# A change to a kernel

A Trainium2 kernel in raw Bass. Each change is traced through the code before it is run; then its result is given, and at the end why.

## The inputs

From the reference program:

~~~python
D_MODEL = 1024
BATCH = 1
SEQ = 512
DEPTH = 1
DEC_BATCH = 1
DEC_SEQ = 512
PAST_LEN = 128
GRID_W = 64
ROPE_THETA = 10000.0
Q_BLOCK = 128
RMS_EPS = 1e-6
GQA_HEADS = 8
GQA_KV_HEADS = 2
GQA_HEAD_DIM = 64
MLA_HEADS = 8
MLA_Q_LORA = 256
MLA_KV_LORA = 128
MLA_NOPE = 64
MLA_ROPE = 32
MLA_V = 64
D_GQA_OUT = GQA_HEADS * GQA_HEAD_DIM
D_MLA_OUT = MLA_HEADS * MLA_V
D_MIX = D_GQA_OUT + D_MLA_OUT
IN_SPLITS = (
    GQA_HEADS * GQA_HEAD_DIM,
    GQA_KV_HEADS * GQA_HEAD_DIM,
    GQA_KV_HEADS * GQA_HEAD_DIM,
    MLA_Q_LORA,
    MLA_KV_LORA,
    MLA_ROPE,
)
D_IN = sum(IN_SPLITS)
N_EXPERTS = 16
CAPACITY_FACTOR = 2
D_FF_EXPERT = 1024
kernel_name = "hybrid_gqa_mla_ec_moe_encoder"
_drawn_inputs = setup_inputs
def setup_inputs(seed: int = 0) -> dict:
    key = jax.random.key(seed)
    ks = jax.random.split(key, 24)
    f32 = jnp.float32
    def nrm(k, shape, fan_in):
        return jax.random.normal(k, shape, f32) * (fan_in ** -0.5)
    def gain(k, n):
        return 1.0 + 0.02 * jax.random.normal(k, (n,), f32)
    return {
        'x_prompt': jax.random.normal(ks[0], (BATCH, SEQ, D_MODEL), f32),
        'x_sample': jax.random.normal(ks[1], (DEC_BATCH, DEC_SEQ, D_MODEL), f32),
        'norm_attn': gain(ks[2], D_MODEL),
        'w_in': nrm(ks[3], (D_MODEL, D_IN), D_MODEL),
        'gqa_q_norm': gain(ks[4], GQA_HEAD_DIM),
        'gqa_k_norm': gain(ks[5], GQA_HEAD_DIM),
        'mla_q_a_norm': gain(ks[6], MLA_Q_LORA),
        'mla_w_uq': nrm(ks[7], (MLA_Q_LORA, MLA_HEADS * (MLA_NOPE + MLA_ROPE)), MLA_Q_LORA),
        'mla_q_nope_norm': gain(ks[8], MLA_NOPE),
        'mla_q_pe_norm': gain(ks[9], MLA_ROPE),
        'mla_kv_a_norm': gain(ks[10], MLA_KV_LORA),
        'mla_w_ukv': nrm(ks[11], (MLA_KV_LORA, MLA_HEADS * (MLA_NOPE + MLA_V)), MLA_KV_LORA),
        'mla_k_nope_norm': gain(ks[12], MLA_NOPE),
        'mla_k_pe_norm': gain(ks[13], MLA_ROPE),
        'out_norm_a': gain(ks[14], D_GQA_OUT),
        'out_norm_b': gain(ks[15], D_MLA_OUT),
        'w_o': nrm(ks[16], (D_MIX, D_MODEL), D_MIX),
        'norm_ffn': gain(ks[17], D_MODEL),
        'w_router': nrm(ks[18], (D_MODEL, N_EXPERTS), D_MODEL),
        'w_gate': nrm(ks[19], (N_EXPERTS, D_MODEL, D_FF_EXPERT), D_MODEL),
        'w_up': nrm(ks[20], (N_EXPERTS, D_MODEL, D_FF_EXPERT), D_MODEL),
        'w_down': nrm(ks[21], (N_EXPERTS, D_FF_EXPERT, D_MODEL), D_FF_EXPERT),
    }
def setup_inputs(seed=0):
    import zlib
    import numpy as np
    out = dict(_drawn_inputs(seed))
    spreads = {}
    factors = {'gqa_q_norm': 4.338,
     'gqa_k_norm': 3.893,
     'mla_q_a_norm': 3.763,
     'mla_q_nope_norm': 4.543,
     'mla_q_pe_norm': 6.606,
     'mla_k_nope_norm': 4.623,
     'mla_k_pe_norm': 7.026,
     'out_norm_a': 4.165,
     'out_norm_b': 4.308,
     'norm_ffn': 4.272}
    for name, (base, spread) in spreads.items():
        noise = np.random.default_rng([zlib.crc32(name.encode()), seed]).standard_normal(out[name].shape)
        drawn = base * np.exp(spread * noise) if base else spread * noise
        out[name] = __import__('jax').numpy.asarray(drawn.astype(out[name].dtype))
    for name, factor in factors.items():
        out[name] = (out[name] * factor).astype(out[name].dtype)
    return out
~~~

## The kernel

This version passes the check below. Parts that the changes do not touch are left out, as marked.

~~~python
from contextlib import ExitStack
import numpy as np
import concourse.bass as bass
from concourse import mybir
F32 = mybir.dt.float32
F32R = mybir.dt.float32r
U32 = mybir.dt.uint32
ALU = mybir.AluOpType
ACT = mybir.ActivationFunctionType
AX = mybir.AxisListType
P = 128
BANK = 512
EPS = 1e-6
SETS, SEQ, D = 2, 512, 1024
GRID_W, ROPE_THETA = 64, 10000.0
TS = SEQ // P
T = SETS * TS
KD = D // P
QH, KVH, HD = 8, 2, 64
MH, Q_LORA, KV_LORA, NOPE, PE_D, VD = 8, 256, 128, 64, 32, 64
QK = NOPE + PE_D
C_K = QH * HD
C_V = C_K + KVH * HD
C_CQ = C_V + KVH * HD
# ... lines 25 to 32 left out
EXPERTS, FF = 16, 1024
CAP = 2 * SEQ // EXPERTS
# ... lines 35 to 68 left out
class Steps:
    def __init__(self, engine, sem):
        self.engine, self.sem, self.n = engine, sem, 0
    def did(self, instruction):
        instruction.then_inc(self.sem, 1)
        self.n += 1
    def wait(self):
        self.engine.wait_ge(self.sem, self.n)
def build(nc, a, out):
# ... lines 78 to 81 left out
    h2_dram = nc.dram_tensor("h2", [T * P, D], F32).ap()
    h2_rows = h2_dram.rearrange("(t p) d -> t p d", p=P)
    with ExitStack() as ctx:
        sb = lambda name, shape, dt=F32: ctx.enter_context(nc.sbuf_tensor(name, shape, dt))
        ps = ctx.enter_context(nc.psum_tensor("ps", [P, 8, BANK], F32))
# ... lines 87 to 89 left out
        k["ident"] = sb("ident", [P, P])
# ... lines 91 to 99 left out
        k["gates"] = sb("gates", [EXPERTS, SETS * CAP])
        k["idx8"] = sb("idx8", [EXPERTS, SETS * CAP], U32)
# ... lines 102 to 176 left out
        wo["h2"] = [om3(f"h2_{i}", [P, D]) for i in range(2)]
        wo["gffn"] = om3("gffn", [P, D])
        wo["sq"] = om3("sqo", [P, D])
        wo["wr"] = om3("wr", [P, KD, EXPERTS])
        wo["small"] = om3("smallo", [P, 128])
        assert om3.at <= weights_at, (om3.at - weights_at)
# ... lines 183 to 185 left out
        assert mm.at <= temps_at
# ... lines 187 to 189 left out
        moe["xe"] = mm("xe", [P, D])
# ... lines 191 to 196 left out
        moe["y"] = mm("y", [P, D])
        moe["gT"] = mm("gT", [P, EXPERTS])
        moe["idxf"] = mm("idxf", [EXPERTS, SETS * CAP])
        moe["idxT"] = mm("idxT", [P, EXPERTS], U32)
        moe["take"] = mm("take", [P, 1], U32)
        moe["give"] = mm("give", [P, 1], U32)
        assert mm.at <= end, (mm.at, end)
# ... lines 204 to 211 left out
def project(nc, s, a, x_dram, k, tp, w, pj, q_rows, kv_rows, w_raw, uq_raw, ukv_raw, ps, banks, o_stored):
    first = s == 0
    x, xhi, xlo, chi, clo, sq, ra, small = (tp[n] for n in ("x", "xhi", "xlo", "chi", "clo", "sq", "ra", "small"))
    ssx, rx = small[:, 0:TS], small[:, TS:2 * TS]
    ssa, rsa = small[:, 8:8 + STATS], small[:, 24:24 + STATS]
    ssk, rsk = small[:, 40:40 + MH], small[:, 48:48 + MH]
    ssb, rsb = small[:, 56:56 + 2 * MH], small[:, 72:72 + 2 * MH]
# ... lines 219 to 222 left out
    with Phase(nc, s) as phase:
# ... lines 224 to 238 left out
        with nc.Block() as block:
            @block.sync
            def _(sp):
                sp.dma_start(x[0][:], x_dram[TS * s]).then_inc(x_loaded[0], 16)
                if first:
                    sp.wait_ge(rows_set, 1)
                    for row, name, n in ((G_ATTN, "norm_attn", D), (G_QA, "mla_q_a_norm", Q_LORA),
                                         (G_KVA, "mla_kv_a_norm", KV_LORA), (G_OUT, "out_norm_a", C_K),
                                         (G_OUT + C_K // P, "out_norm_b", MH * VD)):
# ... lines 248 to 260 left out
            def _(pool):
                steps = Steps(pool, psteps)
                if first:
# ... lines 264 to 266 left out
                    at = 0
                    for name, n in (("gqa_q_norm", HD), ("gqa_k_norm", HD), ("mla_q_pe_norm", PE_D), ("mla_k_pe_norm", PE_D)):
                        pool.dma_start(tp["gb"][:, at:at + n], a[name].partition_broadcast(P)).then_inc(tables_loaded, 16)
                        at += n
                    steps.did(pool.memset(k["minus_half"][:], -0.5))
                    steps.did(pool.memset(k["ident"][:], 0.0))
                    steps.wait()
                    pool.affine_select(out=k["ident"][:], in_=k["ident"][:], compare_op=ALU.not_equal, fill=1.0,
                                       base=0, pattern=[[-1, P]], channel_multiplier=1).then_inc(ident_ready, 1)
                    pool.wait_ge(const_loaded, 16)
                def inverse_root(dst, src, done):
                    steps.did(pool.tensor_scalar(src, src, 1.0, EPS, ALU.mult, ALU.add))
                    steps.wait()
                    pool.tensor_tensor(dst, src, k["minus_half"][:, 0:src.shape[1]], ALU.pow).then_inc(done, 1)
                def mean(src, at):
                    steps.did(pool.tensor_tensor(src, src, k["invn"][:, at:at + src.shape[1]], ALU.mult))
                    steps.wait()
                def x_norm(t):
                    pool.wait_ge(ssx_done, t + 1)
                    steps.did(pool.tensor_scalar(ssx[:, t:t + 1], ssx[:, t:t + 1], 1.0 / D, EPS, ALU.mult, ALU.add))
                    steps.wait()
# ... lines 288 to 290 left out
                for t in range(TS + 2):
                    if t >= 2:
                        pool.wait_ge(stat_k, t - 1)
                        mean(ssk, 0)
                        inverse_root(rsk, ssk, rk_done)
                        pool.wait_ge(stat_b, t - 1)
                        mean(ssb, STATS)
                        inverse_root(rsb, ssb, rb_done)
                    if t < TS:
                        pool.wait_ge(stat_a, t + 1)
                        mean(ssa, 0)
                        inverse_root(rsa, ssa, ra_done)
# ... lines 303 to 305 left out
            def _(pe):
                if first:
                    pe.wait_ge(ident_ready, 1)
                    pe.wait_ge(gains_loaded, 7 * 16)
                    pe.transpose(ps[:, 5, 0:G_ROWS], tp["grow"][:], k["ident"][0:G_ROWS, 0:G_ROWS]).then_inc(gt_ready, 1)
                def x_transposes(t):
# ... lines 312 to 314 left out
                    for b in range(2):
                        for i in range(4):
                            c = 4 * b + i
                            last = pe.transpose(xt_ps[b][:, i * P:(i + 1) * P], x[t % 2][:, c * P:(c + 1) * P], k["ident"][:])
                        last.then_inc(xt_ready, 1)
                x_transposes(0)
                x_transposes(1)
                for t in range(TS + 2):
                    if t >= 2:
# ... lines 324 to 327 left out
                        for n in range(2):
                            cols = slice(n * BANK, (n + 1) * BANK)
                            pe.matmul(u_ps[:, cols], chi[:, 2, :], w["ukvhi"][:, cols], start=True, stop=False)
                            pe.matmul(u_ps[:, cols], chi[:, 2, :], w["ukvlo"][:, cols], start=False, stop=False)
                            last = pe.matmul(u_ps[:, cols], clo[:, 2, :], w["ukvhi"][:, cols], start=False, stop=True)
                        last.then_inc(ukv_done, 1)
                    if t < TS:
                        if t:
                            pe.wait_ge(pj_done, 2 * t)
                        for c in range(KD):
# ... lines 338 to 340 left out
                            for lhs, rhs in ((xhi[t % 2], "whi"), (xhi[t % 2], "wlo"), (xlo[t % 2], "whi")):
                                for lo, up in chunks:
                                    last = pe.matmul(pj_ps[:, lo:up], lhs[:, c, :], w[rhs][:, c, lo:up],
                                                     start=(c == 0 and rhs == "whi" and lhs is xhi[t % 2]),
                                                     stop=(c == KD - 1 and lhs is xlo[t % 2]))
                        last.then_inc(proj_done, 1)
                    if 1 <= t <= TS:
# ... lines 348 to 353 left out
                        for i in range(3):
                            last = pe.transpose(c_ps[:, i * P:(i + 1) * P], pj[:, u, C_CQ + i * P:C_CQ + (i + 1) * P], k["ident"][:])
                        last.then_inc(ct_ready, 1)
                    if t + 2 < TS:
                        x_transposes(t + 2)
                    if 1 <= t <= TS:
# ... lines 360 to 365 left out
                        for n in range(2):
                            dst = u_ps[:, n * BANK:n * BANK + half]
                            for i in range(2):
                                for lhs, rhs in ((chi, "uqhi"), (chi, "uqlo"), (clo, "uqhi")):
                                    last = pe.matmul(dst, lhs[:, i, :], w[rhs][:, i, n * half:(n + 1) * half],
                                                     start=(i == 0 and rhs == "uqhi" and lhs is chi), stop=(i == 1 and lhs is clo))
                        last.then_inc(uq_done, 1)
            @block.scalar
            def _(act):
# ... lines 375 to 385 left out
                def x_high(t):
# ... lines 387 to 398 left out
                    act.activation(sq[:, 0:D], x[t % 2][:], ACT.Square, accum_out=ssx[:, t:t + 1]).then_inc(ssx_done, 1)
# ... lines 400 to 403 left out
                for t in range(TS + 2):
# ... lines 405 to 415 left out
                    if t < TS:
# ... lines 417 to 427 left out
                        act.activation(sq[:], pj_ps, ACT.Square, scale=rx[:, t:t + 1]).then_inc(pj_done, 1)
# ... lines 429 to 436 left out
            def _(dve):
# ... lines 438 to 440 left out
                def rotate(rows_ap, heads, rot, tab_ap, tmp):
# ... lines 442 to 444 left out
                    for b in range(2):
                        for i in range(2):
                            steps.did(dve.tensor_tensor(tv[:, :, i, b, :], v[:, :, i, 1 - b, :],
                                                        sin[:, i, b, :].unsqueeze(1).to_broadcast([P, heads, rot // 4]), ALU.mult))
                    steps.wait()
                    steps.did(dve.tensor_tensor(rows_ap, rows_ap, tab_ap[:, 0, :].unsqueeze(1).to_broadcast([P, heads, rot]), ALU.mult))
                    steps.wait()
                    return dve.tensor_tensor(rows_ap, rows_ap, tmp.rearrange("p (h c) -> p h c", h=heads), ALU.add)
                def split_weights():
                    for i in range(KD):
                        dve.wait_ge(whi_done, i + 1)
                        dve.scalar_tensor_tensor(out=w["wlo"][:, i, :], in0=w_raw[:, i, :], scalar=k["gcol"][:, G_ATTN + i:G_ATTN + i + 1],
                                                 in1=w["whi"][:, i, :].bitcast(F32), op0=ALU.mult, op1=ALU.subtract).then_inc(wlo_done, 1)
                    for i in range(2):
                        dve.wait_ge(whi_done, KD + 1 + i)
                        dve.scalar_tensor_tensor(out=w["uqlo"][:, i, :], in0=uq_raw[:, i, :], scalar=k["gcol"][:, G_QA + i:G_QA + i + 1],
                                                 in1=w["uqhi"][:, i, :].bitcast(F32), op0=ALU.mult, op1=ALU.subtract).then_inc(wlo_done, 1)
                    dve.wait_ge(whi_done, KD + 3)
                    dve.scalar_tensor_tensor(out=w["ukvlo"][:], in0=ukv_raw[:], scalar=k["gcol"][:, G_KVA:G_KVA + 1],
                                             in1=w["ukvhi"][:].bitcast(F32), op0=ALU.mult, op1=ALU.subtract).then_inc(wlo_done, 1)
                def tables():
                    dve.wait_ge(tables_loaded, 5 * 16)
                    at = 0
                    for name, rot, c0 in (("gq", HD, 0), ("gk", HD, 0), ("gqp", PE_D, 2 * HD), ("gkp", PE_D, 2 * HD)):
                        g = tp["gb"][:, at:at + rot]
                        gv = g.rearrange("p (a b q) -> p a b q", a=2, b=2)
                        at += rot
                        cos, sin = k["tab"][:, :, c0:c0 + rot], k["tab"][:, :, c0 + rot:c0 + 2 * rot]
                        steps.did(dve.tensor_tensor(k[name][:, :, 0, :], cos, g.unsqueeze(1).to_broadcast([P, TS, rot]), ALU.mult))
                        sv = sin.rearrange("p i (a b q) -> p i a b q", a=2, b=2)
                        ov = k[name][:, :, 1, :].rearrange("p i (a b q) -> p i a b q", a=2, b=2)
                        for i in range(2):
                            for b in range(2):
                                steps.did(dve.tensor_tensor(ov[:, :, i, b, :], sv[:, :, i, b, :],
                                                            gv[:, i, 1 - b, :].unsqueeze(1).to_broadcast([P, TS, rot // 4]), ALU.mult))
                    steps.wait()
                if first:
# ... lines 482 to 484 left out
                    dve.tensor_scalar(k["gcol"][:, G_QN:G_QN + 1], k["gcol"][:, G_QN:G_QN + 1], float(QK) ** -0.5, None,
                                      ALU.mult).then_inc(gcol_ready, 1)
                def x_low(t):
                    for b in range(2):
                        dve.wait_ge(xhi_done, 2 * t + b + 1)
                        cols = slice(4 * b, 4 * b + 4)
                        dve.tensor_tensor(xlo[t % 2][:, cols, :], xt_ps[b].rearrange("p (a c) -> p a c", a=4),
                                          xhi[t % 2][:, cols, :].bitcast(F32), ALU.subtract).then_inc(xlo_done, 1)
# ... lines 493 to 497 left out
                for t in range(TS + 2):
                    if t >= 2:
# ... lines 500 to 506 left out
                        steps.wait()
                        steps.did(dve.tensor_tensor(tmp, kn, kn, ALU.mult))
                        steps.wait()
                        dve.tensor_reduce(ssk, tmp, AX.X, ALU.add).then_inc(stat_k, 1)
                        steps.did(dve.tensor_copy(kv_rows[:, u, :, NOPE:QK],
# ... lines 512 to 515 left out
                        steps.did(dve.tensor_tensor(tmp, q[:, :, 0:NOPE], q[:, :, 0:NOPE], ALU.mult))
                        steps.wait()
                        steps.did(dve.tensor_reduce(ssb[:, 0:MH], tmp, AX.X, ALU.add))
                        steps.wait()
                        tmp2 = ra[:, 0:MH * PE_D].rearrange("p (h c) -> p h c", h=MH)
                        steps.did(dve.tensor_tensor(tmp2, q[:, :, NOPE:QK], q[:, :, NOPE:QK], ALU.mult))
                        steps.wait()
                        dve.tensor_reduce(ssb[:, MH:2 * MH], tmp2, AX.X, ALU.add).then_inc(stat_b, 1)
                    if 1 <= t <= TS:
                        u = t - 1
                        dve.wait_ge(chi_done, u + 1)
                        dve.tensor_tensor(clo[:], c_ps.rearrange("p (a c) -> p a c", a=3), chi[:].bitcast(F32),
                                          ALU.subtract).then_inc(clo_done, 1)
                    if t < TS:
# ... lines 530 to 532 left out
                        steps.did(dve.tensor_reduce(ssa[:, heads:heads + 1], sq[:, C_CQ:C_CKV], AX.X, ALU.add))
                        steps.did(dve.tensor_reduce(ssa[:, heads + 1:heads + 2], sq[:, C_CKV:C_KPE], AX.X, ALU.add))
                        steps.did(dve.tensor_reduce(ssa[:, heads + 2:heads + 3], sq[:, C_KPE:D_IN], AX.X, ALU.add))
                        dve.tensor_reduce(ssa[:, 0:heads], sq[:, 0:C_V].rearrange("p (h c) -> p h c", h=heads),
                                          AX.X, ALU.add).then_inc(stat_a, 1)
# ... lines 538 to 540 left out
                        steps.did(dve.tensor_scalar(row[:, C_CKV:C_KPE], row[:, C_CKV:C_KPE], rsa[:, heads + 1:heads + 2], None, ALU.mult))
                        dve.tensor_scalar(row[:, C_CQ:C_CKV], row[:, C_CQ:C_CKV], rsa[:, heads:heads + 1], None, ALU.mult).then_inc(c_normed, 1)
                        steps.did(dve.tensor_scalar(row[:, C_KPE:D_IN], row[:, C_KPE:D_IN], rsa[:, heads + 2:heads + 3], None, ALU.mult))
                        qk = row[:, 0:C_V].rearrange("p (h c) -> p h c", h=heads)
                        steps.did(dve.tensor_tensor(qk, qk, broadcast(rsa[:, 0:heads], heads, HD), ALU.mult))
                        steps.wait()
                        kpe = row[:, C_KPE:D_IN].rearrange("p (h c) -> p h c", h=1)
                        steps.did(rotate(kpe, 1, PE_D, k["gkp"][:, t], ra[:, 0:PE_D]))
                        steps.wait()
                        steps.did(rotate(qk[:, 0:QH], QH, HD, k["gq"][:, t], ra[:, 0:C_K]))
                        steps.did(rotate(qk[:, QH:], KVH, HD, k["gk"][:, t], ra[:, C_K:C_V]))
                        steps.wait()
                    if t >= 2:
# ... lines 554 to 557 left out
                        steps.did(dve.tensor_tensor(kn, kn, broadcast(rsk, MH, NOPE), ALU.mult))
                        dve.wait_ge(rb_done, u + 1)
                        steps.did(dve.tensor_tensor(q[:, :, 0:NOPE], q[:, :, 0:NOPE], broadcast(rsb[:, 0:MH], MH, NOPE), ALU.mult))
                        steps.did(dve.tensor_tensor(q[:, :, NOPE:QK], q[:, :, NOPE:QK], broadcast(rsb[:, MH:2 * MH], MH, PE_D), ALU.mult))
                        steps.wait()
                        steps.did(rotate(q[:, :, NOPE:QK], MH, PE_D, k["gqp"][:, u], ra[:, 0:MH * PE_D]))
                        steps.wait()
def attend(nc, s, a, k, att, wo, pj, q_rows, kv_rows, ps, banks, o_rows, o_stored, wo_loaded):
# ... lines 566 to 581 left out
    S_BANKS, T_BANKS, OT_BANK, O_BANK, PREP = (0, 1, 2), (3, 4), 5, 6, 7
    PAIRS = NU // 2
    pthi, ptlo, ot, otv = (att[n] for n in ("pthi", "ptlo", "ot", "otv"))
    with Phase(nc, s) as phase:
# ... lines 586 to 592 left out
        with nc.Block() as block:
# ... lines 594 to 598 left out
            def pair_cols(u):
                return slice(u % 2 * P, (u % 2 + 1) * P)
            @block.sync
            def _(sp):
# ... lines 603 to 607 left out
                sp.dma_start(o_rows[TS * s:TS * (s + 1)].rearrange("t p d -> p t d"), pj[:, :, 0:D]).then_inc(o_stored, 16)
            @block.tensor
            def _(pe):
                def prepare(kind, h):
# ... lines 612 to 614 left out
                    for i in range(TS):
                        if h < QH:
                            c = h * HD if kind == "q" else C_K + h // GROUP * HD
# ... lines 618 to 621 left out
                        last = pe.transpose(dst, src, k["ident"][:])
                    last.then_inc(prep_ready, 1)
                def scores(u):
# ... lines 625 to 629 left out
                    dst, q, kk, cols = ps[:, S_BANKS[u % 3], :], h % 2, key_of[h] % 2, slice(i * P, (i + 1) * P)
                    if h < QH:
                        pe.matmul(dst, qhi[q][:, cols], khi[kk][:], start=True, stop=False)
                        last = pe.matmul(dst, qhi[q][:, cols], klo[kk][:], start=False, stop=True)
                    else:
                        pe.matmul(dst, qhi[q][0:QK, cols], khi[kk][0:QK, :], start=True, stop=False)
                        pe.matmul(dst, qhi[q][0:QK, cols], klo[kk][0:QK, :], start=False, stop=False)
                        last = pe.matmul(dst, qlo[q][0:QK, cols], khi[kk][0:QK, :], start=False, stop=True)
                    last.then_inc(score_ready, 1)
                def transpose_probs(u):
# ... lines 640 to 642 left out
                    for i in range(TS):
                        cols = slice(i * P, (i + 1) * P)
                        last = pe.transpose(ps[:, T_BANKS[u % 2], cols], att["p"][u % 2][:, cols], k["ident"][:])
                    last.then_inc(pt_ready, 1)
                def values(m):
# ... lines 648 to 654 left out
                    cols = slice(qi * P, (qi + 2) * P)
                    for part, i in [("hi", 0)] + [("lo", i) for i in range(TS)] + [("hi", i) for i in range(1, TS)]:
                        if part == "hi":
                            last = pe.matmul(ps[:, OT_BANK, cols], v[:, i].rearrange("p a c -> p (a c)"), pthi[m % 2][:, i, :],
# ... lines 659 to 661 left out
                    last.then_inc(pv_done, 1)
                def transpose_output(h):
# ... lines 664 to 666 left out
                    for i in range(TS):
                        last = pe.transpose(ps[:, O_BANK, i * VD:(i + 1) * VD], ot[:, i * P:(i + 1) * P], k["ident"][0:VD, 0:VD])
                    last.then_inc(o_ready, 1)
# ... lines 670 to 683 left out
            def _(act):
# ... lines 685 to 710 left out
                for u in range(NU + STEPS):
# ... lines 712 to 724 left out
                    if u < NU:
# ... lines 726 to 728 left out
                        act.activation(att["p"][u % 2][:], ps[:, S_BANKS[u % 3], :], ACT.Exp, bias=att["nmax"][:, u:u + 1],
                                       accum_out=att["sum"][:, u:u + 1]).then_inc(exp_done, 1)
# ... lines 731 to 740 left out
            def _(dve):
                def prepare(kind, h):
# ... lines 743 to 745 left out
                    if h < QH and kind == "q":
                        dst = qhi[h % 2]
                        dve.scalar_tensor_tensor(out=dst[HD:P, :], in0=src[0:HD, :], scalar=float(HD) ** -0.5,
                                                 in1=dst[0:HD, :].bitcast(F32), op0=ALU.mult, op1=ALU.subtract).then_inc(prep_lo, 1)
                    elif h < QH:
                        kk = key_of[h] % 2
                        for rows in (slice(0, HD), slice(HD, P)):
                            last = dve.tensor_tensor(klo[kk][rows, :], src[0:HD, :], khi[kk][rows, :].bitcast(F32), ALU.subtract)
                        last.then_inc(prep_lo, 1)
                    else:
                        hi, lo = (qhi[h % 2], qlo[h % 2]) if kind == "q" else (khi[key_of[h] % 2], klo[key_of[h] % 2])
                        g = G_QN if kind == "q" else G_KN
                        dve.scalar_tensor_tensor(out=lo[0:QK, :], in0=src[0:QK, :], scalar=k["gcol"][0:QK, g:g + 1],
                                                 in1=hi[0:QK, :].bitcast(F32), op0=ALU.mult, op1=ALU.subtract).then_inc(prep_lo, 1)
                for kind, h in due.get(-1, []):
                    prepare(kind, h)
                for u in range(NU + STEPS):
                    if u < NU:
                        dve.wait_ge(score_ready, u + 1)
                        dve.tensor_reduce(att["nmax"][:, u:u + 1], ps[:, S_BANKS[u % 3], :], AX.X, ALU.max,
                                          negate=True).then_inc(max_done, 1)
# ... lines 767 to 772 left out
                    if 0 <= u - 3 < NU:
# ... lines 774 to 776 left out
                        dve.tensor_tensor(ptlo[v // 2 % 2][:, :, cols], ps[:, T_BANKS[v % 2], :].rearrange("p (a c) -> p a c", a=TS),
                                          pthi[v // 2 % 2][:, :, cols].bitcast(F32), ALU.subtract).then_inc(ptlo_done, 1)
                    if u % TS == 0 and u < NU and key_of[u // TS] != (key_of[u // TS - 1] if u else -1):
# ... lines 780 to 782 left out
                        dve.tensor_tensor(v[:, :, 1, :], value_of(h), v[:, :, 0, :].bitcast(F32), ALU.subtract).then_inc(vlo_done, 1)
                    for kind, h in due.get(u, []):
                        prepare(kind, h)
                    if last_set and u % 8 == 5 and u // 8 < KD:
                        i = u // 8
                        dve.wait_ge(wo_hi, i + 1)
                        dve.scalar_tensor_tensor(out=wo["lo"][:, i, :], in0=wo["raw"][:, i, :], scalar=k["gcol"][:, G_OUT + i:G_OUT + i + 1],
                                                 in1=wo["hi"][:, i, :].bitcast(F32), op0=ALU.mult, op1=ALU.subtract).then_inc(wo_lo, 1)
                    if u >= 9 and (u - 9) % TS == 0:
                        h = (u - 9) // TS
                        cols = slice(TS * h, TS * (h + 1))
                        dve.wait_ge(exp_done, TS * (h + 1))
                        dve.reciprocal(att["rsum"][:, cols], att["sum"][:, cols]).then_inc(rsum_done, 1)
                        dve.wait_ge(o_ready, h + 1)
                        dve.wait_ge(rsum_done, h + 1)
                        dve.tensor_tensor(pj[:, :, h * VD:(h + 1) * VD],
                                          ps[:, O_BANK, 0:TS * VD].rearrange("p (i c) -> p i c", i=TS),
                                          att["rsum"][:, cols].unsqueeze(2).to_broadcast([P, TS, VD]), ALU.mult).then_inc(o_done, 1)
def load_chunk(sp, a, moe, raw_loaded, e, j):
    slot = moe["raw"][j % RING]
    if j < 8:
        half, group, name = j // 4, j % 4 // 2, "w_gate" if j % 2 == 0 else "w_up"
        src = a[name][bass.ds(e, 1), group * CK * P:(group + 1) * CK * P, half * BANK:(half + 1) * BANK]
        src = src.rearrange("e (k p) n -> p (e k) n", p=P)
        dst = slot[:].rearrange("p (k n) -> p k n", k=CK)
    else:
        i = 2 * (j - 8)
        src = a["w_down"][bass.ds(e, 1), i * P:(i + 2) * P, :].rearrange("e (k p) n -> p (e k) n", p=P)
        dst = slot[:].rearrange("p (k n) -> p k n", k=2)
    sp.dma_start(dst, src).then_inc(raw_loaded[j % RING], 16)
# ... lines 813 to 822 stand in the diff
        o_loaded, xr_loaded = [sem("o_loaded0"), sem("o_loaded1")], [sem("xr_loaded0"), sem("xr_loaded1")]
        small_loaded, x1_stored, h2_stored = sem("small_loaded"), [sem("x1_stored0"), sem("x1_stored1")], [sem("h2_stored0"), sem("h2_stored1")]
        sso_done, ro_done, on_done = sem("sso_done"), sem("ro_done"), sem("on_done")
        ot_ready, othi_done, otlo_done = sem("ot_ready"), sem("othi_done"), sem("otlo_done")
        wo_done, x1_done, ss2_done, r2_done, h2_done = sem("wo_done"), sem("x1_done"), sem("ss2_done"), sem("r2_done"), sem("h2_done")
        ht_ready, ht_copied, lg_ready = sem("ht_ready"), sem("ht_copied"), sem("lg_ready")
        lmax_done, lexp_done, lrec_done, aff_done = sem("lmax_done"), sem("lexp_done"), sem("lrec_done"), sem("aff_done")
        at_ready, at_done, psteps, vsteps = sem("at_ready"), sem("at_done"), sem("pool_steps_r"), sem("vector_steps_r")
        with nc.Block() as block:
            @block.sync
            def _(sp):
                sp.wait_ge(o_stored, 16 * SETS)
                sp.dma_start(gffn[:], a["norm_ffn"].partition_broadcast(P)).then_inc(small_loaded, 16)
                sp.dma_start(wr[:], a["w_router"].rearrange("(k p) e -> p k e", p=P)).then_inc(small_loaded, 16)
                for t in range(T):
                    if t >= 2:
                        sp.wait_ge(ot_ready, 2 * (t - 1))
                        sp.wait_ge(x1_done, 2 * (t - 1))
                    sp.dma_start(o[t % 2][:], o_rows[t]).then_inc(o_loaded[t % 2], 16)
                    sp.dma_start(xr[t % 2][:], x_dram[t]).then_inc(xr_loaded[t % 2], 16)
                    if t < RING:
                        load_chunk(sp, a, moe, raw_loaded, 0, t)
            @block.gpsimd
            def _(pool):
                steps = Steps(pool, psteps)
                def inverse_root(dst, src, n, done):
# ... lines 849 to 863 stand in the diff
                for i in range(2):
                    pool.wait_ge(x1_stored[i], 16 * T // 2)
                    pool.wait_ge(h2_stored[i], 16 * T // 2)
# ... lines 867 to 881 stand in the diff
                        if u:
                            pe.wait_ge(x1_done, 2 * u)
                        for c in range(KD):
                            for lhs, rhs in ((othi[u % 2], "hi"), (othi[u % 2], "lo"), (otlo[u % 2], "hi")):
                                for n in range(2):
                                    cols = slice(n * BANK, (n + 1) * BANK)
                                    last = pe.matmul(WO[:, cols], lhs[:, c, :], wo[rhs][:, c, cols],
# ... lines 889 to 894 stand in the diff
                        if u:
                            pe.wait_ge(at_done, u)
                        pe.transpose(AT, aff, k["ident"][:]).then_inc(at_ready, 1)
                    if 2 <= t <= T + 1:
                        u = t - 2
                        pe.wait_ge(h2_done, u + 1)
                        if u:
                            pe.wait_ge(ht_copied, 2 * u)
                        for b in range(2):
                            for i in range(4):
                                c = 4 * b + i
                                last = pe.transpose(ps[:, HT[b], i * P:(i + 1) * P], h2[u % 2][:, c * P:(c + 1) * P], k["ident"][:])
                            last.then_inc(ht_ready, 1)
                        if u == 0:
                            pe.wait_ge(small_loaded, 32)
                        else:
                            pe.wait_ge(lexp_done, u)
                        for c in range(KD):
                            pe.wait_ge(ht_copied, 2 * u + c // 4 + 1)
                            last = pe.matmul(LG, h2T[:, c, :], wr[:, c, :], start=(c == 0), stop=(c == KD - 1))
# ... lines 915 to 929 stand in the diff
                                act.wait_ge(wo_done, t - 1)
                            act.activation(othi[t % 2][:, 4 * b:4 * b + 4, :], ps[:, OT[b], :].rearrange("p (a c) -> p a c", a=4),
                                           ACT.Copy).then_inc(othi_done, 1)
# ... lines 933 to 942 stand in the diff
                            act.wait_ge(ht_ready, 2 * u + b + 1)
                            if u and b == 0:
                                act.wait_ge(lg_ready, u)
                            act.activation(h2T[:, 4 * b:4 * b + 4, :], ps[:, HT[b], :].rearrange("p (a c) -> p a c", a=4),
                                           ACT.Copy).then_inc(ht_copied, 1)
# ... lines 948 to 1008 stand in the diff
    X, G, U, Y = (0, 1), (2, 3), (4, 5), (6, 7)
    LAST = EXPERTS - 1
    with Phase(nc, "m") as phase:
        sem = phase.sem
        hi_done, lo_done, chunk_used = sem("hi_done"), sem("lo_done"), sem("chunk_used")
        idx_float, route_ready, gates_ready, idx_ready = sem("idx_float"), sem("route_ready"), sem("gates_ready"), sem("idx_ready")
        xe_loaded, xt_ready, xehi_done, xelo_done = sem("xe_loaded"), sem("xe_transposed"), sem("xehi_done"), sem("xelo_done")
        gu_done, silu_done, h_done = sem("gu_done"), sem("silu_done"), sem("h_done")
        ht_ready, hthi_done, htlo_done = sem("h_transposed"), sem("hthi_done"), sem("htlo_done")
        y_ready, y_done, y_free, added = sem("y_ready"), sem("y_done"), sem("y_free"), sem("added")
        vsteps, psteps = sem("vector_steps_e"), sem("pool_steps_e")
        with nc.Block() as block:
# ... lines 1021 to 1061 left out
            def _(pe):
                def transposes(src, bank, cols, ready):
                    for i in range(4):
                        last = pe.transpose(ps[:, bank, i * P:(i + 1) * P], src[:, cols + i * P:cols + (i + 1) * P], k["ident"][:])
                    last.then_inc(ready, 1)
                def gate_up(e, j):
# ... lines 1068 to 1071 left out
                    for i in range(CK):
                        c = group * CK + i
                        cols = slice(i * BANK, (i + 1) * BANK)
# ... lines 1075 to 1078 left out
                        for bank, w in ((G[half], g), (U[half], u)):
                            last = pe.matmul(ps[:, bank, :], xelo[:, c, :], hi[w][:, cols], start=False, stop=stop)
                            if i == CK - 1 and not (stop and bank == U[half]):
                                last.then_inc(chunk_used, 1)
                    if c == KD - 1:
                        last.then_inc(gu_done, 1)
                def down(e, j):
                    pe.wait_ge(lo_done, e * CHUNKS + j + 1)
                    w = j % RING
                    for i in range(2):
                        f = 2 * (j - 8) + i
                        for lhs, part in ((hthi, hi), (hthi, lo), (htlo, hi)):
                            for n in range(2):
                                cols = slice(i * D + n * BANK, i * D + (n + 1) * BANK)
                                last = pe.matmul(ps[:, Y[n], :], lhs[:, f, :], part[w][:, cols],
                                                 start=(f == 0 and part is hi and lhs is hthi), stop=(f == KD - 1 and lhs is htlo))
                    last.then_inc(y_ready if j == CHUNKS - 1 else chunk_used, 1)
                def expert(e, more):
# ... lines 1097 to 1100 left out
                    transposes(h, X[0], 0, ht_ready)
# ... lines 1102 to 1105 left out
                    transposes(h, X[1], BANK, ht_ready)
                    down(e, 9)
                    if more:
                        pe.wait_ge(xe_loaded, 16 * e + 32)
                        transposes(xe, X[0], 0, xt_ready)
                    pe.wait_ge(htlo_done, 2 * e + 2)
                    down(e, 10)
                    if more:
                        transposes(xe, X[1], BANK, xt_ready)
                    down(e, 11)
                pe.wait_ge(route_ready, 1)
                pe.transpose(ps[:, Y[0], 0:EXPERTS], k["gates"][:], k["ident"][0:EXPERTS, 0:EXPERTS])
                pe.transpose(ps[:, Y[0], P:P + EXPERTS], moe["idxf"][:], k["ident"][0:EXPERTS, 0:EXPERTS]).then_inc(route_ready, 1)
                pe.wait_ge(xe_loaded, 16)
                transposes(xe, X[0], 0, xt_ready)
                transposes(xe, X[1], BANK, xt_ready)
# ... lines 1122 to 1139 left out
            def _(act):
                def split(e, j, wait=True):
                    act.wait_ge(raw_loaded[j % RING], 16 * (e * (CHUNKS // RING) + j // RING + 1))
                    if wait:
                        wait_used(act, e, j)
                    act.activation(hi[j % RING][:], raw[j % RING][:], ACT.Copy).then_inc(hi_done, 1)
                def high(dst, b, ready, n, done):
                    act.wait_ge(ready, n)
                    act.activation(dst[:, 4 * b:4 * b + 4, :], ps[:, X[b], :].rearrange("p (a c) -> p a c", a=4), ACT.Copy).then_inc(done, 1)
# ... lines 1149 to 1177 left out
                for j in range(RING):
                    split(0, j, wait=False)
# ... lines 1180 to 1186 left out
            def _(dve):
                steps = Steps(dve, vsteps)
                def split(e, j):
                    dve.wait_ge(hi_done, e * CHUNKS + j + 1)
                    dve.tensor_tensor(lo[j % RING][:], raw[j % RING][:], hi[j % RING][:].bitcast(F32), ALU.subtract).then_inc(lo_done, 1)
                def low(dst, part, b, ready, n, done):
                    dve.wait_ge(ready, n)
                    cols = slice(4 * b, 4 * b + 4)
                    dve.tensor_tensor(dst[:, cols, :], ps[:, X[b], :].rearrange("p (a c) -> p a c", a=4),
                                      part[:, cols, :].bitcast(F32), ALU.subtract).then_inc(done, 1)
                def product(e, half):
                    cols = slice(half * BANK, (half + 1) * BANK)
                    dve.wait_ge(silu_done, 2 * e + half + 1)
                    dve.tensor_tensor(h[:, cols], ps[:, U[half], :], silu[:, cols], ALU.mult).then_inc(h_done, 1)
                def expert(e, more):
# ... lines 1202 to 1207 left out
                    split(e, 10)
                    split(e, 11)
                    product(e, 1)
                    if more:
                        split(e + 1, 0)
                        split(e + 1, 1)
                    low(htlo, hthi, 1, hthi_done, 2 * e + 2, htlo_done)
                    if more:
                        split(e + 1, 2)
                        low(xelo, xehi, 0, xehi_done, 2 * e + 3, xelo_done)
                        split(e + 1, 3)
# ... lines 1219 to 1225 stand in the diff
                dve.wait_ge(route_ready, 2)
                dve.tensor_copy(moe["idxT"][:], ps[:, Y[0], P:P + EXPERTS]).then_inc(idx_ready, 1)
                dve.tensor_copy(moe["gT"][:], ps[:, Y[0], 0:EXPERTS]).then_inc(gates_ready, 1)
                for j in range(RING):
                    split(0, j)
                for b in range(2):
                    low(xelo, xehi, b, xehi_done, b + 1, xelo_done)
                with dve.Fori(0, LAST) as e:
                    expert(e, True)
                expert(LAST, False)
# ... lines 1236 to 1238 left out
def kernel(x_prompt, x_sample, **weights):
# ... lines 1240 to 1244 left out
    named = {"x": _np.concatenate([_np.asarray(x_prompt).reshape(SEQ, D), _np.asarray(x_sample).reshape(SEQ, D)]),
# ... lines 1246 to 1249 left out
    out = nc.dram_tensor("out", (SETS * SEQ, D), _mybir.dt.float32, kind="ExternalOutput").ap()
# ... lines 1251 to 1253 left out
    return got[0:SEQ].reshape(1, SEQ, D), got[SEQ:].reshape(1, SEQ, D)
~~~

## The check

Each version is built for the chip and then run in the instruction-level simulator with its race detector on. The run must end, and the outputs must be finite and agree with the reference within bounds. A version can fail by a data race, a semaphore race, a deadlock, NaN or inf, wrong values, a read of memory that it has not written, or a refusal by the build. The simulator fills memory that was never written with NaN and refuses most reads of bytes that still belong to an earlier tile. The race detector takes semaphore waits and drains, with what follows from them, as order. Queue order serves between TensorE's matmuls and transposes, except in the row-tile case below; on another engine it does not order a compute instruction's write after an earlier compute instruction's read, whatever the distance. It also counts as data races, when nothing orders them, two engines on one PSUM bank and 32-partition quadrant, reads included; two matmuls from different row tiles of one tiling mode into one bank and quadrant; and two Pool instructions in which different Q7 cores both read or both write the same 16 partitions, the cores being counted from each operand's start partition. A wait on an engine's compute instruction covers its earlier compute instructions. Most reads of SBUF or PSUM bytes last written under another tensor's name are refused, padding included.

## Change 1, to the kernel above

~~~diff
--- before.py
+++ after.py
@@ -813,10 +813,11 @@
 def route(nc, a, x_dram, k, wo, moe, ps, banks, o_rows, out_rows, h2_rows, raw_loaded, o_stored):
     o, xr, h2, gffn, sq, wr, small = (wo[n] for n in ("o", "x", "h2", "gffn", "sq", "wr", "small"))
     othi, otlo, x1, h2T = (wo[n] for n in ("othi", "otlo", "x1", "h2T"))
-    sso, ro = small[:, 0:2], small[:, 2:4]
-    ss2, r2 = small[:, 4:5], small[:, 5:6]
-    lmax, lsum, lrec = small[:, 6:7], small[:, 7:8], small[:, 8:9]
-    aff = small[:, 16:16 + EXPERTS]
+    column = lambda at, t, n=1: small[:, at + n * t:at + n * t + n]
+    sso, ro = (lambda t: column(0, t, 2)), (lambda t: column(16, t, 2))
+    ss2, r2 = (lambda t: column(32, t)), (lambda t: column(40, t))
+    lmax, lsum, lrec = (lambda t: column(48, t)), (lambda t: column(56, t)), (lambda t: column(64, t))
+    aff = small[:, 72:72 + EXPERTS]
     OT, WO, HT, LG, AT = (0, 1), banks(2, 2), (4, 5), ps[:, 6, 0:EXPERTS], ps[0:EXPERTS, 7, 0:P]
     with Phase(nc, "m") as phase:
         sem = phase.sem
@@ -849,15 +850,17 @@
                     steps.did(pool.tensor_scalar(src, src, 1.0 / n, EPS, ALU.mult, ALU.add))
                     steps.wait()
                     pool.tensor_tensor(dst, src, k["minus_half"][:, 0:src.shape[1]], ALU.pow).then_inc(done, 1)
+                def group_norm(t):
+                    pool.wait_ge(sso_done, 2 * t + 2)
+                    inverse_root(ro(t), sso(t), C_K, ro_done)
+                group_norm(0)
                 for t in range(T + 1):
-                    if t < T:
-                        pool.wait_ge(sso_done, 2 * t + 2)
-                        inverse_root(ro, sso, C_K, ro_done)
+                    if t + 1 < T:
+                        group_norm(t + 1)
                     if t >= 1:
                         u = t - 1
                         pool.wait_ge(ss2_done, u + 1)
-                        inverse_root(r2, ss2, D, r2_done)
-                        pool.wait_ge(x1_done, 2 * u + 2)
+                        inverse_root(r2(u), ss2(u), D, r2_done)
                         pool.dma_start(out_rows[u], x1[u % 2][:]).then_inc(x1_stored[u % 2], 16)
                         pool.wait_ge(h2_done, u + 1)
                         pool.dma_start(h2_rows[u], h2[u % 2][:]).then_inc(h2_stored[u % 2], 16)
@@ -867,15 +870,6 @@
             @block.tensor
             def _(pe):
                 for t in range(T + 3):
-                    if t < T:
-                        pe.wait_ge(on_done, 2 * t + 2)
-                        if t:
-                            pe.wait_ge(otlo_done, 2 * t)
-                        for b in range(2):
-                            for i in range(4):
-                                c = 4 * b + i
-                                last = pe.transpose(ps[:, OT[b], i * P:(i + 1) * P], o[t % 2][:, c * P:(c + 1) * P], k["ident"][:])
-                            last.then_inc(ot_ready, 1)
                     if 1 <= t <= T:
                         u = t - 1
                         pe.wait_ge(otlo_done, 2 * u + 2)
@@ -889,6 +883,15 @@
                                                      start=(c == 0 and rhs == "hi" and lhs is othi[u % 2]),
                                                      stop=(c == KD - 1 and lhs is otlo[u % 2]))
                         last.then_inc(wo_done, 1)
+                    if t < T:
+                        pe.wait_ge(on_done, 2 * t + 2)
+                        if t:
+                            pe.wait_ge(otlo_done, 2 * t)
+                        for b in range(2):
+                            for i in range(4):
+                                c = 4 * b + i
+                                last = pe.transpose(ps[:, OT[b], i * P:(i + 1) * P], o[t % 2][:, c * P:(c + 1) * P], k["ident"][:])
+                            last.then_inc(ot_ready, 1)
                     if t >= 3:
                         u = t - 3
                         pe.wait_ge(aff_done, u + 1)
@@ -915,15 +918,20 @@
                         last.then_inc(lg_ready, 1)
             @block.scalar
             def _(act):
+                def squares(t):
+                    act.wait_ge(o_loaded[t % 2], 16 * (t // 2 + 1))
+                    if t:
+                        act.wait_ge(sso_done, 2 * t)
+                        if t >= 2:
+                            act.wait_ge(ss2_done, t - 1)
+                    for n in range(2):
+                        cols = slice(n * C_K, (n + 1) * C_K)
+                        act.activation(sq[:, cols], o[t % 2][:, cols], ACT.Square, accum_out=sso(t)[:, n:n + 1]).then_inc(sso_done, 1)
+                squares(0)
                 for t in range(T + 2):
+                    if t + 1 < T:
+                        squares(t + 1)
                     if t < T:
-                        act.wait_ge(o_loaded[t % 2], 16 * (t // 2 + 1))
-                        if t:
-                            act.wait_ge(ro_done, t)
-                            act.wait_ge(ss2_done, t - 1) if t > 1 else None
-                        for n in range(2):
-                            cols = slice(n * C_K, (n + 1) * C_K)
-                            act.activation(sq[:, cols], o[t % 2][:, cols], ACT.Square, accum_out=sso[:, n:n + 1]).then_inc(sso_done, 1)
                         for b in range(2):
                             act.wait_ge(ot_ready, 2 * t + b + 1)
                             if t >= 2 and b == 0:
@@ -933,10 +941,8 @@
                     if 1 <= t <= T:
                         u = t - 1
                         act.wait_ge(x1_done, 2 * u + 2)
-                        act.wait_ge(sso_done, 2 * min(t + 1, T))
-                        if u:
-                            act.wait_ge(r2_done, u)
-                        act.activation(sq[:], x1[u % 2][:], ACT.Square, accum_out=ss2).then_inc(ss2_done, 1)
+                        act.wait_ge(sso_done, 2 * min(t + 2, T))
+                        act.activation(sq[:], x1[u % 2][:], ACT.Square, accum_out=ss2(u)).then_inc(ss2_done, 1)
                     if t >= 2:
                         u = t - 2
                         for b in range(2):
@@ -948,61 +954,69 @@
                         act.wait_ge(lmax_done, u + 1)
                         if u:
                             act.wait_ge(at_ready, u)
-                        act.activation(aff, LG, ACT.Exp, bias=lmax, accum_out=lsum).then_inc(lexp_done, 1)
+                        act.activation(aff, LG, ACT.Exp, bias=lmax(u), accum_out=lsum(u)).then_inc(lexp_done, 1)
             @block.vector
             def _(dve):
                 steps = Steps(dve, vsteps)
+                def group_rows(t):
+                    dve.wait_ge(ro_done, t + 1)
+                    for n in range(2):
+                        cols = slice(n * C_K, (n + 1) * C_K)
+                        dve.tensor_scalar(o[t % 2][:, cols], o[t % 2][:, cols], ro(t)[:, n:n + 1], None, ALU.mult).then_inc(on_done, 1)
+                group_rows(0)
                 for t in range(T + 3):
-                    if t < T:
-                        dve.wait_ge(ro_done, t + 1)
-                        for n in range(2):
-                            cols = slice(n * C_K, (n + 1) * C_K)
-                            dve.tensor_scalar(o[t % 2][:, cols], o[t % 2][:, cols], ro[:, n:n + 1], None, ALU.mult).then_inc(on_done, 1)
-                        for b in range(2):
-                            dve.wait_ge(othi_done, 2 * t + b + 1)
-                            dve.tensor_tensor(otlo[t % 2][:, 4 * b:4 * b + 4, :], ps[:, OT[b], :].rearrange("p (a c) -> p a c", a=4),
-                                              othi[t % 2][:, 4 * b:4 * b + 4, :].bitcast(F32), ALU.subtract).then_inc(otlo_done, 1)
                     if 1 <= t <= T:
                         u = t - 1
                         dve.wait_ge(wo_done, u + 1)
                         dve.wait_ge(xr_loaded[u % 2], 16 * (u // 2 + 1))
                         if u >= 2:
                             dve.wait_ge(x1_stored[u % 2], 16 * (u // 2))
-                            dve.wait_ge(h2_stored[u % 2], 16 * (u // 2))
+                            dve.wait_ge(h2_done, u - 1)
                         for n in range(2):
                             cols = slice(n * BANK, (n + 1) * BANK)
                             dve.tensor_tensor(x1[u % 2][:, cols], WO[:, cols], xr[u % 2][:, cols], ALU.add).then_inc(x1_done, 1)
+                    if t < T:
+                        for b in range(2):
+                            dve.wait_ge(othi_done, 2 * t + b + 1)
+                            dve.tensor_tensor(otlo[t % 2][:, 4 * b:4 * b + 4, :], ps[:, OT[b], :].rearrange("p (a c) -> p a c", a=4),
+                                              othi[t % 2][:, 4 * b:4 * b + 4, :].bitcast(F32), ALU.subtract).then_inc(otlo_done, 1)
+                    if t + 1 < T:
+                        group_rows(t + 1)
+                    if 1 <= t <= T:
                         if u == 0:
                             dve.wait_ge(small_loaded, 32)
+                        if u >= 2:
+                            dve.wait_ge(h2_stored[u % 2], 16 * (u // 2))
                         dve.wait_ge(x1_done, 2 * u + 2)
                         dve.wait_ge(r2_done, u + 1)
-                        dve.scalar_tensor_tensor(out=h2[u % 2][:], in0=x1[u % 2][:], scalar=r2, in1=gffn[:],
+                        dve.scalar_tensor_tensor(out=h2[u % 2][:], in0=x1[u % 2][:], scalar=r2(u), in1=gffn[:],
                                                  op0=ALU.mult, op1=ALU.mult).then_inc(h2_done, 1)
                     if t >= 3:
                         u = t - 3
                         dve.wait_ge(at_ready, u + 1)
                         dve.tensor_copy(k["affT"][:, u * P:(u + 1) * P], AT).then_inc(at_done, 1)
-                        if u == TS - 1:
-                            dve.wait_ge(at_done, u + 1)
-                            top_tokens(dve, k, 0, steps)
                     if 2 <= t <= T + 1:
                         u = t - 2
                         dve.wait_ge(lg_ready, u + 1)
-                        dve.tensor_reduce(lmax, LG, AX.X, ALU.max, negate=True).then_inc(lmax_done, 1)
+                        dve.tensor_reduce(lmax(u), LG, AX.X, ALU.max, negate=True).then_inc(lmax_done, 1)
                         dve.wait_ge(lexp_done, u + 1)
-                        dve.reciprocal(lrec, lsum).then_inc(lrec_done, 1)
+                        dve.reciprocal(lrec(u), lsum(u)).then_inc(lrec_done, 1)
                         dve.wait_ge(lrec_done, u + 1)
-                        dve.tensor_scalar(aff, aff, lrec, None, ALU.mult).then_inc(aff_done, 1)
-def top_tokens(dve, k, s, steps):
+                        dve.tensor_scalar(aff, aff, lrec(u), None, ALU.mult).then_inc(aff_done, 1)
+                    if t >= 3 and TS - 1 <= t - 3 < TS - 1 + CAP // 8:
+                        dve.wait_ge(at_done, t - 2)
+                        top_eight(dve, k, 0, t - 3 - (TS - 1), steps)
+                for r in range(max(0, T - TS + 1), CAP // 8):
+                    top_eight(dve, k, 0, r, steps)
+def top_eight(dve, k, s, r, steps):
     aff = k["affT"][:, s * SEQ:(s + 1) * SEQ]
-    for r in range(CAP // 8):
-        cols = slice(s * CAP + 8 * r, s * CAP + 8 * r + 8)
-        steps.did(dve.max(k["gates"][:, cols], aff))
-        steps.wait()
-        steps.did(dve.max_index(k["idx8"][:, cols], k["gates"][:, cols], aff))
-        steps.wait()
-        steps.did(dve.match_replace(aff, k["gates"][:, cols], aff, -1.0))
-        steps.wait()
+    cols = slice(s * CAP + 8 * r, s * CAP + 8 * r + 8)
+    steps.did(dve.max(k["gates"][:, cols], aff))
+    steps.wait()
+    steps.did(dve.max_index(k["idx8"][:, cols], k["gates"][:, cols], aff))
+    steps.wait()
+    steps.did(dve.match_replace(aff, k["gates"][:, cols], aff, -1.0))
+    steps.wait()
 def experts(nc, a, k, moe, ps, banks, out, h2_dram, raw_loaded):
     raw, hi, lo = moe["raw"], moe["hi"], moe["lo"]
     xe, xehi, xelo, silu, h, hthi, htlo, y = (moe[n] for n in ("xe", "xehi", "xelo", "silu", "h", "hthi", "htlo", "y"))
@@ -1219,7 +1233,8 @@
                         low(xelo, xehi, 1, xehi_done, 2 * e + 4, xelo_done)
                         split(e + 1, 4)
                         split(e + 1, 5)
-                top_tokens(dve, k, 1, steps)
+                for r in range(CAP // 8):
+                    top_eight(dve, k, 1, r, steps)
                 steps.did(dve.tensor_copy(moe["idxf"][:], k["idx8"][:]))
                 steps.wait()
                 dve.tensor_scalar(moe["idxf"][:, CAP:2 * CAP], moe["idxf"][:, CAP:2 * CAP], float(SEQ), None, ALU.add).then_inc(route_ready, 1)
~~~

### Trace

1. Hunks in the diff's order.
 - Names: `sso, ro, ss2, r2, lmax, lsum, lrec` become per-tile columns of `small`. `aff` moves to columns 72 to 88.
 - Pool: `group_norm(t)` runs one tile ahead. The `x1_done` wait before the store of `x1` goes. `r2(u)` and `ss2(u)` are used.
 - PE: the transposes into `OT` (banks 0, 1) move after the `WO` matmuls (banks 2, 3).
 - ACT: `squares(t)` is called once before the loop and then as `squares(t + 1)` at the top of each trip. Its waits are on `o_loaded`, `sso_done` and `ss2_done`. The `ro_done` and `r2_done` waits go. The `sso_done` bound before the `x1` square becomes `2 * min(t + 2, T)`.
 - DVE: `group_rows` runs one tile ahead, and the `x1` add moves to the front. The `h2_stored` wait moves to the `h2` write, with `h2_done` in its old place. The token selection is spread over trips as `top_eight`.
 - `experts`: calls `top_eight` 8 times for set 1.

2. Columns of `small`. T = 2 * 4 = 8 tiles. `sso` takes 0 to 16, `ro` 16 to 32, `ss2` 32 to 40, `r2` 40 to 48, `lmax` 48 to 56, `lsum` 56 to 64, `lrec` 64 to 72 and `aff` 72 to 88. The tile is `wo["small"] = om3("smallo", [P, 128])`, so 88 of 128 columns are used and none overlap. Does any read come before its write? `sso(t)` is written by the ACT `accum_out`, `ro(t)` by Pool's `pow` after it, and `lsum(u)` by the Exp. Each is written first and read after a semaphore. The removed `ro_done` and `r2_done` waits on ACT protected reused columns, and those columns are no longer reused. This closes.

3. Pool's order. `group_norm(0)` waits for `sso_done` 2, trip 0 calls `group_norm(1)` waiting for 4, and trip 1 calls `group_norm(2)` waiting for 6. Then comes `pool.wait_ge(ss2_done, 1)`. Is `x1` complete before its store without the `x1_done` wait? `ss2_done` u + 1 is incremented by an ACT square that itself follows `act.wait_ge(x1_done, 2 * u + 2)`. The order follows through that chain.

4. PE, first trips. Trip 0 waits for `on_done` 2 and transposes tile 0, so `ot_ready` is 2. Trip 1 waits for `otlo_done` 2, runs `WO` for tile 0 so that `wo_done` is 1, then waits for `on_done` 4 and transposes tile 1 into `OT`. Are the earlier readers of `OT` finished? `otlo_done` 2 comes after DVE's two reads, and those follow `othi_done` 1 and 2, which are ACT's reads. Banks 0 and 1 are free. In trip 2, `WO` for tile 1 needs `otlo_done` 4.

5. DVE, first trips. `group_rows(0)` waits for `ro_done` 1. Trip 0 writes `otlo` of tile 0 after `othi_done` 1 and 2, then runs `group_rows(1)` after `ro_done` 2. Trip 1 adds `x1` of tile 0 after `wo_done` 1, giving `x1_done` 2, then waits for `othi_done` 3 for tile 1. In `group_rows(1)`, the write to `o[1]` follows ACT's read of it through `sso_done` 4 and `ro_done` 2. No unordered pair appears here.

6. SP loads. For tile 2, `sp.wait_ge(ot_ready, 2)` and `sp.wait_ge(x1_done, 2)` are met by PE trip 0 and DVE trip 1. `o[0]` and `xr[0]` are reloaded, and `o_loaded[0]` reaches 32. The slot's readers are done: the transposes by `ot_ready`, and DVE's scaling and ACT's squares earlier in that chain.

7. ACT, run by hand.
 - Before the loop, `squares(0)` waits for `o_loaded[0]` 16 and increments `sso_done` to 2.
 - Trip 0 calls `squares(1)`: `o_loaded[1]` 16, `sso_done` 2, and no `ss2_done` wait because its t is 1. `sso_done` becomes 4. Then two `othi` copies of tile 0 bring `othi_done` to 2.
 - Trip 1 calls `squares(2)` first. It waits for `o_loaded[0]` 32, which step 6 provides, then `sso_done` 4, which is met. Since its t is 2, it then runs `act.wait_ge(ss2_done, t - 1)`, which is `ss2_done` 1.

 Who brings `ss2_done` to 1? The only increment is `act.activation(sq[:], x1[u % 2][:], ACT.Square, accum_out=ss2(u)).then_inc(ss2_done, 1)` under `if 1 <= t <= T`, with u = t - 1. Its first run is in ACT's own trip 1, after `squares(2)` and after the `othi` copies of tile 1.

8. Can another engine, or an earlier trip, supply that increment? Pool only waits on `ss2_done`. PE, DVE and SP do not touch it. Trip 0 fails the test `1 <= t`. At the top of ACT trip t the semaphore stands at t - 1, while `squares(t + 1)` asks for t. In the version before, the same wait stood in trip t for tile t and asked for t - 1, which trips 1 to t - 1 had supplied. Moving the call one trip forward without changing the number makes ACT wait for an instruction later in its own stream. The Trainium skill states that ScalarE's queue is strict FIFO, so that square cannot overtake the wait.

9. What the others do meanwhile. DVE trip 1 stops at `othi_done` 3 and PE trip 2 at `otlo_done` 4. Pool stops inside `group_norm(2)` at `sso_done` 6, and SP at the tile 3 load on `ot_ready` 4, since PE trip 1 does finish transposing tile 1. Correction of that last item: `ot_ready` does reach 4, so SP stops on `x1_done` 4 instead. None of these can raise `ss2_done`. The stop does not depend on timing.

10. Does a race come before the stop? The executed part is tiles 0 and 1. `squares(1)` rewrites `sq` after `sso_done` 2, which orders it after `squares(0)`. `x1[0]` is written once and not yet read. `WO` is read after `wo_done` 1, while PE then writes only banks 0 and 1. In those banks, PE's tile 1 transposes complete with `ot_ready`, and DVE's next read is behind `othi_done` 3. None is found.

11. Remaining places.
 - `top_eight` in `route`: the condition `3 <= t - 3 < 11` gives trips 6 to 10 and r = 0 to 4, and the loop after gives r = 5, 6, 7. All 8 rounds run.
 - Set 0's columns of `affT` are complete at `at_done` 4, and trip 6 waits for t - 2 = 4. Later copies write columns from 512 on.
 - The `h2[u % 2]` write has its `h2_stored` wait. The `x1[u % 2]` rewrite waits for `h2_done` u - 1, the last DVE read of tile u - 2, and for `x1_stored`. ACT's read of that tile precedes Pool's store through `ss2_done`.
 - The square's new bound `2 * min(t + 2, T)` matches the squares issued by trip t.
 - In `experts`, the loop over 8 rounds repeats the former body with the same waits.

12. Weighing. The columns, banks, slots and selection rounds all close. One fault remains, certain on every schedule: in ACT trip 1, `squares(2)` waits for `ss2_done` 1, whose only source lies further on in the same queue. No race or wrong value was found ahead of it. The forecast is that the kernel stops in `route` with all engines waiting, a deadlock.

Verdict before the run: it deadlocks (chance of passing: 2 in 100).

### Result

The version deadlocked.

~~~text
DeadlockException: Deadlock detected!
simulate(): machine quiescent with 19 timeline(s) still parked — deadlock:
  core 0 I-6652: parked on SemWait { wait: SyncWait { sync_type: semaphore, id: 124, ant_name: Some("x1_done_m"), wait_mode: sem_ge_imm, wait_value: Some(4), wait_reg: None }, receive_overhead_ns: 0 }
  core 0 I-6684: parked on SemWait { wait: SyncWait { sync_type: semaphore, id: 117, ant_name: Some("sso_done_m"), wait_mode: sem_ge_imm, wait_value: Some(6), wait_reg: None }, receive_overhead_ns: 35 }
  core 0 I-6838: parked on SemWait { wait: SyncWait { sync_type: semaphore, id: 122, ant_name: Some("otlo_done_m"), wait_mode: sem_ge_imm, wait_value: Some(4), wait_reg: None }, receive_overhead_ns: 12 }
  core 0 I-7501: parked on SemWait { wait: SyncWait { sync_type: semaphore, id: 125, ant_name: Some("ss2_done_m"), wait_mode: sem_ge_imm, wait_value: Some(1), wait_reg: None }, receive_overhead_ns: 8 }
[cut]
~~~

## Trying a fix

Step 7 found it: I-7501, parked on `ss2_done_m` 1, is ACT in `squares(2)`, ahead of the square that raises it; the waits for 4, 6 and 4 follow. The call moved one trip earlier, so the bound must drop by one, to `t - 2` from `t >= 3`.

~~~diff
--- before.py
+++ after.py
@@ -923,6 +923,6 @@
                     if t:
                         act.wait_ge(sso_done, 2 * t)
-                        if t >= 2:
-                            act.wait_ge(ss2_done, t - 1)
+                        if t >= 3:
+                            act.wait_ge(ss2_done, t - 2)
                     for n in range(2):
                         cols = slice(n * C_K, (n + 1) * C_K)
~~~

`squares(3)` now asks for `ss2_done` 1, supplied by ACT trip 1, and `squares(7)` asks for 5, supplied in trip 5. Each wait still covers the last `x1` square that wrote `sq`. In later trips `x1_done` follows `r2_done` on DVE, which orders successive `x1` squares even without new group squares. The remaining risk is a race in the steady trips that the stop hid; hand tracing finds none there. Chance of passing: 90 in 100.

The patched version passed the check.

The run confirms that the stop is gone and that all trips pass the race detector and the value check, though the patched version was not run on a chip. The patch cures the fault. It keeps the group squares and scaling one tile ahead, gives up no part of the change, and names only the last `x1` square that wrote `sq`. No other printed wait shows the same slip.

## Why change 1 failed

The rule comes from the code: a wait must not need an increment placed behind it on its own engine. The Trainium skill's PSUM page makes the ScalarE queue strict FIFO, so a chip would hang too. Before the change the wait stood in trip t, behind the `x1` squares of trips 1 to t - 1, so `act.wait_ge(ss2_done, t - 1)` was always supplied and ordered the group squares' overwrite of `sq` after the last `x1` square.

The trace in hindsight. The forecast was right, by the true cause. Steps 7 and 8 decided it, and both hold. Step 9 first put SP on `ot_ready` 4 and corrected itself to `x1_done` 4, the value that the message prints. DVE's stop at `othi_done` 3 is not in the part of the message shown. The closings for later tiles in step 11 were untested by the failing run, which stopped early; the patched version, which keeps those lines, supports them in the simulator.

To carry over. When a block with a cumulative wait is moved one trip ahead on its engine, recount the wait at its new place: list the increments that the same queue has already issued there, for the first trip in which the wait is active.
